# A change to a kernel

A Trainium2 kernel in Tile for eight cores. Each change is traced through the code before it is run; then its result is given, and at the end why.

## The inputs

From the reference program:

~~~python
D_MODEL = 2048
BATCH = 1
SEQ = 256
DEPTH = 2
ALPHA = (2.0 * DEPTH) ** 0.25
BETA = (8.0 * DEPTH) ** -0.25
LN_EPS = 1e-5
HEAD_DIM = 64
N_HEADS = D_MODEL // HEAD_DIM
N_KV = N_HEADS // 8
GROUP = N_HEADS // N_KV
WINDOW = 128
BLOCK = 128
QKV_DIM = (N_HEADS + 2 * N_KV) * HEAD_DIM
POOL_WINDOWS = (2, 4, 8, 16)
N_POOL_GROUPS = len(POOL_WINDOWS)
POOL_GC = D_MODEL // N_POOL_GROUPS
N_KEYS = 128
N_EXPERTS = N_KEYS * N_KEYS
PEER_HEADS = 8
PEER_TOPK = 16
PEER_DK = 128
PEER_CHUNK = 128
N_ATTN_LAYERS = (DEPTH + 1) // 2
N_POOL_LAYERS = DEPTH // 2
kernel_name = "hybrid_swa_pool_peer_deepnorm"
_drawn_inputs = setup_float32
def setup_float32(seed: int = 0) -> dict:
    key = jax.random.key(0)
    ks = jax.random.split(key, 14)
    f32 = jnp.float32
    x = jax.random.normal(ks[0], (BATCH, SEQ, D_MODEL), f32)
    w_qkv = jax.random.normal(ks[1], (N_ATTN_LAYERS, D_MODEL, QKV_DIM), f32) * D_MODEL ** -0.5
    col_scale = jnp.concatenate([jnp.ones(((N_HEADS + N_KV) * HEAD_DIM,), f32),
                                 jnp.full((N_KV * HEAD_DIM,), BETA, f32)])
    w_qkv = w_qkv * col_scale
    w_o = jax.random.normal(ks[2], (N_ATTN_LAYERS, N_HEADS * HEAD_DIM, D_MODEL), f32) * (
        (N_HEADS * HEAD_DIM) ** -0.5 * BETA)
    sinks = jax.random.normal(ks[3], (N_ATTN_LAYERS, N_HEADS), f32) * 0.5
    pool_w = jax.random.normal(ks[4], (N_POOL_LAYERS, N_POOL_GROUPS, POOL_GC, POOL_GC), f32) * (
        POOL_GC ** -0.5 * BETA)
    pool_scale = 1.0 + 0.02 * jax.random.normal(ks[5], (N_POOL_LAYERS, D_MODEL), f32)
    ln_gain = 1.0 + 0.02 * jax.random.normal(ks[6], (DEPTH, 2, D_MODEL), f32)
    ln_bias = 0.02 * jax.random.normal(ks[7], (DEPTH, 2, D_MODEL), f32)
    peer_w_query = jax.random.normal(ks[8], (DEPTH, D_MODEL, PEER_HEADS * 2 * PEER_DK), f32) * D_MODEL ** -0.5
    peer_sub_keys = jax.random.normal(ks[9], (DEPTH, PEER_HEADS, 2, N_KEYS, PEER_DK), f32) * PEER_DK ** -0.5
    peer_u = jax.random.normal(ks[10], (DEPTH, N_EXPERTS, D_MODEL), f32) * D_MODEL ** -0.5
    peer_v = jax.random.normal(ks[11], (DEPTH, N_EXPERTS, D_MODEL), f32) * (PEER_HEADS ** -0.5 * BETA)
    return {"x": x, "attn_w_qkv": w_qkv, "attn_w_o": w_o, "attn_sinks": sinks,
            "pool_w": pool_w, "pool_scale": pool_scale, "ln_gain": ln_gain, "ln_bias": ln_bias,
            "peer_w_query": peer_w_query, "peer_sub_keys": peer_sub_keys,
            "peer_u": peer_u, "peer_v": peer_v}
def setup_float32(seed=0):
    import zlib
    import numpy as np
    out = dict(_drawn_inputs(seed))
    spreads = {}
    factors = {'attn_sinks': 6.853, 'pool_scale': 18.957}
    for name, (base, spread) in spreads.items():
        noise = np.random.default_rng([zlib.crc32(name.encode()), seed]).standard_normal(out[name].shape)
        drawn = base * np.exp(spread * noise) if base else spread * noise
        out[name] = __import__('jax').numpy.asarray(drawn.astype(out[name].dtype))
    for name, factor in factors.items():
        out[name] = (out[name] * factor).astype(out[name].dtype)
    return out
def setup_inputs():
    return {k: jnp.asarray(v).astype(jnp.bfloat16) for k, v in setup_float32(0).items()}
~~~

## The kernel

This version passes the check below.

~~~python
import numpy as np
import concourse.bass as bass
from concourse import mybir
from concourse.masks import make_identity
from concourse.kernels.custom_comms.mesh import (
    tile_mesh_allgather_device,
    tile_mesh_alltoall_device,
    tile_mesh_reducescatter_device,
)
BF = mybir.dt.bfloat16
F32 = mybir.dt.float32
U32 = mybir.dt.uint32
AF = mybir.ActivationFunctionType
OP = mybir.AluOpType
AX = mybir.AxisListType
CORES = ("core_a", "core_b", "hbm")
RG = [list(range(8))]
ALPHA = float((2.0 * 2) ** 0.25)
EPS = 1e-5
NEG = -3.0e38
def input_shard_spec():
    return {
        "attn_w_o": (None, CORES, None),
        "peer_w_query": (None, None, CORES),
        "peer_sub_keys": (None, CORES, None, None, None),
        "peer_u": (None, CORES, None),
        "peer_v": (None, CORES, None),
    }
def _bias_table():
    slopes = np.array([2.0 ** (-8.0 * (h + 1) / 32) for h in range(32)], np.float32)
    q = np.arange(128)[:, None]
    s = np.arange(256)[None, :]
    dist = (q + 128 - s).astype(np.float32)
    band = (dist >= 0) & (dist < 128)
    out = np.zeros((8, 128, 4, 256), np.float32)
    import ml_dtypes
    for c in range(8):
        for par in range(2):
            for hp in range(2):
                h = 4 * c + 2 * hp + par
                out[c, :, par * 2 + hp, :] = np.where(band, -slopes[h] * dist, np.float32(-1e30))
    hi = out.astype(ml_dtypes.bfloat16)
    lo = (out - hi.astype(np.float32)).astype(ml_dtypes.bfloat16)
    return np.stack([hi, lo], axis=2)
def _band_tables():
    t = np.arange(128)
    bt = np.zeros((8, 128, 3, 128), np.float32)
    rc = np.zeros((8, 128, 2), np.float32)
    for c in range(8):
        w = (2, 4, 8, 16)[c // 2]
        tp, tt = t[:, None], t[None, :]
        win = ((tp <= tt) & (tp > tt - w)).astype(np.float32)
        cnt_a = np.minimum(t + 1, w).astype(np.float32)
        bt[c, :, 0] = win - np.diag(cnt_a)
        bt[c, :, 1] = win - np.diag(np.full(128, w, np.float32))
        bt[c, :, 2] = (tp - 128 > tt - w).astype(np.float32)
        rc[c, :, 0] = 1.0 / cnt_a
        rc[c, :, 1] = 1.0 / w
    return bt, rc
def kernel(tc, ins, outs):
    nc = tc.nc
    out = outs[0]
    bias_t = nc.inline_tensor(_bias_table(), name="bias_tab")
    bt_np, rc_np = _band_tables()
    import ml_dtypes
    bt_t = nc.inline_tensor(bt_np.astype(ml_dtypes.bfloat16), name="band_tab")
    rc_t = nc.inline_tensor(rc_np, name="rcnt_tab")
    p_ = np.arange(128)
    blk_t = nc.inline_tensor(
        ((p_[:, None] % 16) == (p_[None, :] % 16)).astype(np.float32) / 2048.0, name="blk_tab"
    )
    pid = nc.sync.partition_id()
    def bounded(v, lo, hi):
        return nc.s_assert_within(v, lo, hi, skip_runtime_bounds_check_because="partition_id is in range(8)")
    grp = bounded(pid >> 1, 0, 3)
    with (
        tc.sbuf_pool(name="per", bufs=1) as per,
        tc.psum_pool(name="pacc", bufs=4) as pacc,
        tc.psum_pool(name="ph", bufs=2) as ph,
        tc.psum_pool(name="pm", bufs=2) as pm,
    ):
        def bank(pool, shape, dt=F32, tag="b"):
            return pool.tile(shape, dt, name="ps", tag=tag)
        loads = []
        depth = [3]
        def ld(out, in_, small=False):
            d = nc.sync.dma_start(out=out, in_=in_)
            if small:
                return d
            if len(loads) >= depth[0]:
                tc.add_manual_dep(d.ins, loads[-depth[0]].ins.name,
                                  mybir.DependencyInfo(mybir.DependencyClass.Sync, mybir.DependencyReason.DATA),
                                  reason="keep the DMA queues short for the exchanges")
            loads.append(d)
            return d
        ident = per.tile([128, 128], BF, name="ident")
        make_identity(nc, ident[:])
        iotaT = per.tile([128, 128, 4], BF, name="iotaT")
        nc.gpsimd.iota(iotaT[:], pattern=[[1, 128], [0, 4]], base=0, channel_multiplier=0,
                       allow_small_or_imprecise_dtypes=True)
        iotaC = per.tile([128, 16, 16], BF, name="iotaC")
        nc.gpsimd.iota(iotaC[:], pattern=[[0, 16], [1, 16]], base=0, channel_multiplier=0,
                       allow_small_or_imprecise_dtypes=True)
        mhalf = per.tile([128, 1], F32, name="mhalf")
        nc.vector.memset(mhalf[:], -0.5)
        res = [per.tile([128, 256], F32, name=f"res{h}") for h in range(2)]
        gb = {}
        blk = per.tile([128, 128], F32, name="blk")
        bt = per.tile([128, 3, 128], BF, name="bt")
        rc = per.tile([128, 2], F32, name="rc")
        psc = per.tile([128, 256], BF, name="psc")
        pw = per.tile([128, 4, 256], BF, name="pw")
        UT = [[per.tile([128, 8, 512, 2], BF, name=f"ut{l}_{j}", tag=f"ut{j}") for j in range(4)]
              for l in range(2)]
        raws = {}
        PE_CH = (0, 1)
        def load_u(l, ch):
            raw = per.tile([128, 8, 512], BF, name="raw", tag="raw", bufs=2)[:]
            if l == 0 and ch in PE_CH:
                raw = raw.rearrange("q e f -> q (e f)").rearrange("q (e f) -> q e f", f=2048)
                for e in range(2):
                    r = 256 * ch + 128 * e
                    ld(out=raw[:, e, :], in_=ins["peer_u"][l, r:r + 128, :])
            else:
                u = ins["peer_u"][l].rearrange("(e j) (b f) -> b j e f", j=32, b=4)
                for b in range(4):
                    ld(out=raw[32 * b:32 * b + 32], in_=u[b][:, 8 * ch:8 * ch + 8, :])
            raws[l, ch] = raw
        def flip_u(l, ch, parts=(0, 1)):
            rf = raws[l, ch].bitcast(F32)
            dst = UT[l][ch // 2][:].bitcast(F32).rearrange("q c e o -> q c (e o)")
            for e4 in parts:
                o = 256 * (ch % 2) + 128 * e4
                nc.vector.transpose(
                    dst[:, :, o:o + 128].rearrange("q c (e j) -> q e c j", j=32),
                    rf[:, 4 * e4:4 * e4 + 4, :].rearrange("q e (c i) -> q e c i", i=32),
                )
        perm = {}
        def permute_u(l, ch):
            pv = UT[0][3][:].rearrange("q c e o -> q (c e o)")[:, 4096 * ch:4096 * ch + 4096].rearrange(
                "q (e c x p) -> q e c x p", e=2, c=8, p=2)
            for e in range(2):
                nc.gpsimd.tensor_copy(
                    pv[:, e].bitcast(F32).rearrange("q c (b i) o -> q c b (i o)", b=4),
                    raws[l, ch][:, e, :].bitcast(F32).rearrange("q (b c i) -> q c b i", b=4, c=8))
            perm[l, ch] = pv
        def flip_u_pe(l, ch, parts):
            for part in parts:
                e, half = part // 2, part % 2
                rv = perm[l, ch][:, e].rearrange("q c x p -> q c p x")
                pt = bank(ph, [128, 4, 2, 128], BF)
                for c in range(4):
                    for par in range(2):
                        nc.tensor.transpose(pt[:, c, par, :], rv[:, 4 * half + c, par], ident[:])
                o = 256 * (ch % 2) + 128 * e
                nc.scalar.copy(UT[l][ch // 2][:, 4 * half:4 * half + 4, o:o + 128, :],
                               pt[:].rearrange("q c p e -> q c e p"))
        def load_wq(l):
            wq = per.tile([128, 8, 2, 256], BF, name="wq", tag="wq")
            src = ins["peer_w_query"][l].rearrange("(b c i p) n -> b i c p n", b=4, c=8, i=32, p=2)
            for b in range(4):
                ld(out=wq[32 * b:32 * b + 32], in_=src[b])
            kn = per.tile([128, 2, 128], BF, name="kn", tag="kn")
            ld(out=kn[:], in_=ins["peer_sub_keys"][l, 0].rearrange("p n k -> n p k"))
            return wq, kn
        def flip_keys(kn):
            pt = bank(pm, [128, 2, 128], BF)
            for p in range(2):
                nc.tensor.transpose(pt[:, p, :], kn[:, p, :], ident[:])
            kT = per.tile([128, 2, 128], BF, name="keysT", tag="keysT")
            nc.vector.tensor_copy(kT[:], pt[:])
            return kT
        def load_gb(i, j):
            g = per.tile([128, 256], BF, name=f"g{i}{j}", tag=f"g{j}")
            b = per.tile([128, 256], BF, name=f"b{i}{j}", tag=f"b{j}")
            for dst, nm in ((g, "ln_gain"), (b, "ln_bias")):
                ld(
                    out=dst[:],
                    in_=ins[nm][i, j].rearrange("(dc f) -> dc f", f=256).unsqueeze(1).broadcast_to([8, 16, 256]),
                    small=True,
                )
            gb[i, j] = (g, b)
        def ln_steps(red, half, i, j, fin, want_f32=True):
            box = {}
            def s1():
                z = box["z"] = per.tile([128, 256], F32, name="z", tag="z")
                st = box["st"] = per.tile([128, 4], F32, name="st", tag="st", bufs=2)
                nc.vector.scalar_tensor_tensor(out=z[:], in0=res[half][:], scalar=ALPHA, in1=red[:], op0=OP.mult,
                                               op1=OP.add, accum_out=st[:, 0:1])
            def s2():
                z, st = box["z"], box["st"]
                pmn = bank(pm, [128, 2])
                nc.tensor.matmul(pmn[:, 0:1], blk[:], st[:, 0:1], start=True, stop=True)
                nc.vector.tensor_scalar(out=z[:], in0=z[:], scalar1=pmn[:, 0:1], scalar2=None, op0=OP.subtract)
                sq = box["sq"] = per.tile([128, 256], F32, name="sq", tag="sq")
                nc.vector.scalar_tensor_tensor(out=sq[:], in0=z[:], scalar=1.0, in1=z[:], op0=OP.mult,
                                               op1=OP.mult, accum_out=st[:, 1:2])
            def s3():
                z, st, sq = box["z"], box["st"], box["sq"]
                g, b = gb[i, j]
                pvr = bank(pm, [128, 2])
                nc.tensor.matmul(pvr[:, 0:1], blk[:], st[:, 1:2], start=True, stop=True)
                nc.vector.tensor_scalar(out=st[:, 2:3], in0=pvr[:, 0:1], scalar1=EPS, scalar2=None, op0=OP.add)
                nc.gpsimd.tensor_tensor(out=st[:, 3:4], in0=st[:, 2:3], in1=mhalf[:], op=OP.pow)
                nc.vector.scalar_tensor_tensor(out=sq[:], in0=z[:], scalar=st[:, 3:4], in1=g[:], op0=OP.mult,
                                               op1=OP.mult)
                xb = per.tile([128, 256], BF, name="xb", tag="xb", bufs=2)
                nc.vector.tensor_tensor(out=xb[:], in0=sq[:], in1=b[:], op=OP.add)
                fin(xb)
                if want_f32:
                    nc.gpsimd.tensor_tensor(out=res[half][:], in0=sq[:], in1=b[:], op=OP.add)
            return s1, s2, s3
        def gather_T(xb):
            xl = per.tile([128, 4, 2, 16, 2], BF, name="xl", tag="xl", bufs=2)
            nc.vector.transpose(
                xl[:].bitcast(F32).rearrange("q k d t o -> q (k d t o)"),
                xb[:].bitcast(F32),
            )
            xT = per.tile([128, 8, 4, 2, 16, 2], BF, name="xT", tag="x4", bufs=3)
            tile_mesh_allgather_device(
                tc, xT[:].rearrange("q r k d t p -> q r (k d t p)"), xl[:].rearrange("q k d t p -> q (k d t p)"),
                "R q f -> S q R f", replica_groups=RG)
            return xT
        def gather_nat(xb):
            xn = per.tile([128, 8, 256], BF, name="xn", tag="x4", bufs=3)
            tile_mesh_allgather_device(tc, xn[:], xb[:], "R (dc t) f -> S (R t) dc f",
                                       sizes=dict(dc=8, t=16), replica_groups=RG)
            return xn
        def reduce_scatter(big):
            red = per.tile([128, 256], BF, name="red", tag="red")
            tile_mesh_reducescatter_device(tc, red[:], big[:], "R (S t) (dc f) -> S (dc t) f",
                                           sizes=dict(S=8, t=16, dc=8, f=256), replica_groups=RG)
            return red
        def evac_rows(accs):
            big = per.tile([128, 2048], BF, name="big", tag="big")
            for n in range(4):
                if n % 2 == 0:
                    nc.vector.tensor_copy(big[:, 512 * n:512 * n + 512], accs[n][:])
                else:
                    nc.scalar.copy(big[:, 512 * n:512 * n + 512], accs[n][:])
            return big
        def interleave(main, side):
            for i, m in enumerate(main):
                for f in side.get(i, ()):
                    f()
                m()
            for k in sorted(side):
                if k >= len(main):
                    for f in side[k]:
                        f()
        xT_of = {}
        ENG = mybir.EngineType
        order = tc.manual_schedule(engines={ENG.PE, ENG.DVE, ENG.Activation, ENG.Pool, ENG.SP})
        order.__enter__()
        with tc.sbuf_pool(name="att", bufs=1) as att:
            xs = [att.tile([128, 2048], BF, name=f"x{h}") for h in range(2)]
            nc.scalar.dma_start(out=xs[0][:], in_=ins["x"][0, 0:128, :])
            wsrc = ins["attn_w_qkv"][0].rearrange("(k p) n -> p k n", p=128)
            wqa = att.tile([128, 16, 256], BF, name="wqa")
            for g in range(2):
                ld(out=wqa[:, 8 * g:8 * g + 8, :], in_=wsrc[:, 8 * g:8 * g + 8, bass.ds(pid * 256, 256)], small=True)
            wka = att.tile([128, 16, 128], BF, name="wka")
            ld(out=wka[:, :, 0:64], in_=wsrc[:, :, bass.ds(bounded(2048 + (pid >> 1) * 64, 2048, 2240), 64)], small=True)
            bias = att.tile([128, 2, 4, 256], BF, name="bias")
            ld(out=bias[:].rearrange("q a h s -> q (a h s)"),
               in_=bias_t[bass.ds(pid, 1)].rearrange("o q a h s -> (o q) (a h s)"), small=True)
            snk = att.tile([128, 2, 2], BF, name="snk")
            ld(out=snk[:].rearrange("q a b -> q (a b)"),
               in_=ins["attn_sinks"][:, bass.ds(pid * 4, 4)].broadcast_to([128, 4]), small=True)
            wva = att.tile([128, 16, 64], BF, name="wva")
            ld(out=wva[:], in_=wsrc[:, :, bass.ds(bounded(2304 + (pid >> 1) * 64, 2304, 2496), 64)], small=True)
            ld(out=xs[1][:], in_=ins["x"][0, 128:256, :])
            wo = att.tile([128, 2, 2048], BF, name="wo")
            wos = ins["attn_w_o"][0].rearrange("(k p) n -> p k n", p=128)
            for g in range(2):
                ld(out=wo[:, g, :], in_=wos[:, g, :])
            load_u(0, 0)
            resb = att.tile([128, 2, 256], BF, name="resb")
            for h in range(2):
                ld(out=resb[:, h, :],
                   in_=ins["x"][0, bass.ds(pid * 16 + 128 * h, 16), :].rearrange("t (dc f) -> dc t f", f=256), small=True)
            ld(out=blk[:], in_=blk_t[:], small=True)
            load_gb(0, 0)
            load_u(0, 1)
            wq0, kn0 = load_wq(0)
            warm = att.tile([128, 2], BF, name="warm")
            nc.vector.memset(warm[:], 0.0)
            warmed = att.tile([128, 8, 2], BF, name="warmed")
            tile_mesh_allgather_device(tc, warmed[:], warm[:], "R q f -> S q R f", replica_groups=RG)
            wexp = att.tile([128, 1], F32, name="wexp")
            nc.scalar.activation(wexp[:], mhalf[:], AF.Exp)
            xT = [att.tile([128, 16, 128], BF, name=f"xTa{h}") for h in range(2)]
            def flip_x(h, pool):
                for g in range(2):
                    pt = bank(pool, [128, 8, 128], BF)
                    for k in range(8):
                        nc.tensor.transpose(pt[:, k, :], xs[h][:, 128 * (8 * g + k):128 * (8 * g + k) + 128], ident[:])
                    if g == h:
                        nc.vector.tensor_copy(xT[h][:, 8 * g:8 * g + 8, :], pt[:])
                    else:
                        nc.scalar.copy(xT[h][:, 8 * g:8 * g + 8, :], pt[:])
            snf = att.tile([128, 4], F32, name="snf")
            qT = [att.tile([128, 2, 128], BF, name=f"qT{h}") for h in range(2)]
            kT = att.tile([128, 256], BF, name="kTa")
            vv = att.tile([128, 2, 128], BF, name="vv")
            def att_q(h):
                pq = bank(pacc, [128, 2, 128])
                for m in range(2):
                    for k in range(16):
                        nc.tensor.matmul(pq[:, m, :], wqa[:, k, 128 * m:128 * m + 128], xT[h][:, k, :], start=k == 0, stop=k == 15)
                nc.scalar.mul(qT[h][:], pq[:], 0.125)
            def att_k(h):
                pk = bank(pacc, [128, 128])
                for k in range(16):
                    nc.tensor.matmul(pk[:], wka[:, k, :], xT[h][:, k, :],
                                     start=k == 0, stop=k == 15)
                nc.vector.tensor_copy(kT[:, 128 * h:128 * h + 128], pk[:])
            def att_v(h):
                pv = bank(pacc, [128, 128])
                for k in range(16):
                    nc.tensor.matmul(pv[:], xT[h][:, k, :], wva[:, k, :].unsqueeze(1).broadcast_to([128, 2, 64]),
                                     start=k == 0, stop=k == 15)
                nc.scalar.copy(vv[:, h, :], pv[:])
            box = {}
            def scores(h):
                W = 128 * (h + 1)
                s0 = 256 - W
                sc = att.tile([128, 4, W], F32, name=f"sc{h}")
                mx = att.tile([128, 6, 4], F32, name=f"mx{h}")
                pss = []
                for par in range(2):
                    ps = bank(pm, [128, 2, W])
                    for hl in range(2):
                        nc.tensor.matmul(ps[:], ident[:], bias[:, hl, 2 * par:2 * par + 2, s0:256], start=hl == 0, stop=False)
                    for hp in range(2):
                        nc.tensor.matmul(ps[:, hp, :], qT[h][64 * par:64 * par + 64, hp, :],
                                         kT[64 * par:64 * par + 64, 0:W], start=False, stop=hp == 1)
                    nc.vector.tensor_reduce(out=mx[:, 0, 2 * par:2 * par + 2], in_=ps[:], axis=AX.X, op=OP.max)
                    pss.append(ps)
                nc.vector.tensor_tensor(out=mx[:, 0, :], in0=mx[:, 0, :], in1=snf[:], op=OP.max)
                nc.vector.tensor_scalar(out=mx[:, 1, :], in0=mx[:, 0, :], scalar1=-1.0, scalar2=None, op0=OP.mult)
                nc.vector.tensor_tensor(out=mx[:, 2, :], in0=snf[:], in1=mx[:, 0, :], op=OP.subtract)
                box[h] = (sc, mx, pss)
            def exps(h):
                sc, mx, pss = box[h]
                for s in range(4):
                    nc.scalar.activation(sc[:, s, :], pss[s // 2][:, s % 2, :], AF.Exp, bias=mx[:, 1, s:s + 1],
                                         accum_out=mx[:, 3, s:s + 1])
                nc.scalar.activation(mx[:, 4, :], mx[:, 2, :], AF.Exp)
            def norm(h):
                W = 128 * (h + 1)
                sc, mx, pss = box[h]
                nc.vector.tensor_tensor(out=mx[:, 3, :], in0=mx[:, 3, :], in1=mx[:, 4, :], op=OP.add)
                nc.vector.reciprocal(mx[:, 5, :], mx[:, 3, :])
                pb = att.tile([128, 4, W], BF, name=f"pb{h}")
                for s in range(4):
                    if h == 0:
                        nc.vector.tensor_scalar(out=pb[:, s, :], in0=sc[:, s, :], scalar1=mx[:, 5, s:s + 1],
                                                scalar2=None, op0=OP.mult)
                    else:
                        nc.scalar.mul(pb[:, s, :], sc[:, s, :], mx[:, 5, s:s + 1])
                box["pb", h] = pb
            def probs(h):
                pb = box["pb", h]
                pT = box["pT", h] = att.tile([128, h + 1, 4, 128], BF, name=f"pT{h}")
                pt = bank(pm, [128, h + 1, 4, 128], BF)
                for blkk in range(h + 1):
                    for s in range(4):
                        nc.tensor.transpose(pt[:, blkk, s, :], pb[:, s, 128 * blkk:128 * blkk + 128], ident[:])
                nc.scalar.copy(pT[:], pt[:])
            def heads(h):
                pT = box["pT", h]
                po = bank(pm, [128, 4, 128])
                for blkk in range(h + 1):
                    nc.tensor.matmul(po[:], vv[:, blkk, :], pT[:, blkk], start=blkk == 0, stop=blkk == h)
                oT = box["oT", h] = att.tile([128, 2, 128], BF, name=f"oT{h}")
                nc.vector.tensor_copy(oT[0:64], po[0:64, 0:2, :])
                nc.scalar.copy(oT[64:128], po[64:128, 2:4, :])
            reds = {}
            def att_out(h):
                oT = box["oT", h]
                accs = []
                for n in range(4):
                    a = bank(pacc, [128, 512])
                    for hp in range(2):
                        nc.tensor.matmul(a[:], oT[:, hp, :], wo[:, hp, 512 * n:512 * n + 512], start=hp == 0, stop=hp == 1)
                    accs.append(a)
                reds[h] = reduce_scatter(evac_rows(accs))
            def fin_T(l, h):
                def f(xb):
                    xT_of[l, h] = gather_T(xb)
                return f
            flip_x(0, pm)
            att_q(0)
            nc.vector.tensor_copy(wka[:, :, 64:128], wka[:, :, 0:64])
            att_k(0)
            nc.vector.tensor_copy(snf[:].rearrange("q (par hp) -> q par hp", hp=2), snk[:].rearrange("q hp par -> q par hp"))
            scores(0)
            exps(0)
            norm(0)
            att_v(0)
            probs(0)
            flip_x(1, ph)
            heads(0)
            att_q(1)
            permute_u(0, 0)
            load_u(0, 2)
            att_out(0)
            permute_u(0, 1)
            load_u(0, 3)
            lnA = ln_steps(reds[0], 0, 0, 0, fin_T(0, 0))
            att_k(1)
            att_v(1)
            flip_u_pe(0, 0, (0, 1))
            scores(1)
            exps(1)
            flip_u_pe(0, 0, (2, 3))
            norm(1)
            for h in range(2):
                nc.gpsimd.tensor_copy(res[h][:], resb[:, h, :])
            lnA[0]()
            lnA[1]()
            flip_u_pe(0, 1, (0,))
            lnA[2]()
            probs(1)
            flip_u_pe(0, 1, (1, 2))
            flip_u(0, 2)
            load_u(0, 4)
            heads(1)
            flip_u_pe(0, 1, (3,))
            att_out(1)
            keysT0 = flip_keys(kn0)
            lnB = ln_steps(reds[1], 1, 0, 0, fin_T(0, 1))
            flip_u(0, 3)
            load_u(0, 5)
        with tc.sbuf_pool(name="vp", bufs=1, reuse_waits="tile") as vp:
            V = [[vp.tile([128, 2048], BF, name=f"v{l}_{n}", tag=f"v{n}") for n in range(16)] for l in range(2)]
            def load_v(l):
                for n in range(16):
                    for e in range(2):
                        ld(out=V[l][n][:, 1024 * e:1024 * e + 1024],
                           in_=ins["peer_v"][l, 128 * n:128 * n + 128, 1024 * e:1024 * e + 1024])
            class Route:
                def __init__(self, l, h, wq, keysT):
                    self.l, self.h, self.wq, self.keysT = l, h, wq, keysT
                def qs(self):
                    xT = xT_of[self.l, self.h]
                    pq = bank(pm, [128, 2, 128])
                    for p in range(2):
                        for k in range(16):
                            c, par = k // 2, k % 2
                            nc.tensor.matmul(pq[:, p, :], self.wq[:, c, par, 128 * p:128 * p + 128],
                                             xT[:, :, c % 4, c // 4, :, par], start=k == 0, stop=k == 15)
                    qs = per.tile([128, 2, 128], BF, name="qs", tag="qs", bufs=2)
                    nc.scalar.copy(qs[:], pq[:])
                    ps = self.ps = bank(pm, [128, 2, 128])
                    for p in range(2):
                        nc.tensor.matmul(ps[:, p, :], qs[:, p, :], self.keysT[:, p, :], start=True, stop=True)
                def top1(self):
                    ps = self.ps
                    sv = self.sv = per.tile([128, 2, 16], F32, name="sv", tag="sv", bufs=2)
                    si = self.si = per.tile([128, 2, 16], U32, name="si", tag="si", bufs=2)
                    w = per.tile([128, 2, 128], F32, name="w", tag="w", bufs=1)
                    for p in range(2):
                        nc.vector.max(out=sv[:, p, 0:8], in_=ps[:, p, :])
                        nc.vector.match_replace(out=w[:, p, :], in_to_replace=sv[:, p, 0:8], in_values=ps[:, p, :], imm_value=NEG)
                        nc.vector.max(out=sv[:, p, 8:16], in_=w[:, p, :])
                        nc.vector.max_index(out=si[:, p, 0:8], in_max=sv[:, p, 0:8], in_values=ps[:, p, :])
                        nc.vector.max_index(out=si[:, p, 8:16], in_max=sv[:, p, 8:16], in_values=w[:, p, :])
                def top2(self):
                    sv, si = self.sv, self.si
                    cd = per.tile([128, 256], F32, name="cd", tag="cd", bufs=1)
                    nc.vector.tensor_tensor(
                        out=cd[:].rearrange("q (a b) -> q a b", b=16),
                        in0=sv[:, 0, :].unsqueeze(2).broadcast_to([128, 16, 16]),
                        in1=sv[:, 1, :].unsqueeze(1).broadcast_to([128, 16, 16]), op=OP.add)
                    bst = per.tile([128, 20], F32, name="bst", tag="bst", bufs=2)
                    pos = per.tile([128, 16], U32, name="pos", tag="pos", bufs=2)
                    cd2 = per.tile([128, 256], F32, name="cd2", tag="w", bufs=1)
                    nc.vector.max(out=bst[:, 0:8], in_=cd[:])
                    nc.vector.match_replace(out=cd2[:], in_to_replace=bst[:, 0:8], in_values=cd[:], imm_value=NEG)
                    nc.vector.max(out=bst[:, 8:16], in_=cd2[:])
                    nc.vector.tensor_scalar(out=bst[:, 16:17], in0=bst[:, 0:1], scalar1=-1.0, scalar2=None, op0=OP.mult)
                    ex = per.tile([128, 16], F32, name="ex", tag="ex", bufs=2)
                    nc.scalar.activation(ex[:], bst[:, 0:16], AF.Exp, bias=bst[:, 16:17], accum_out=bst[:, 17:18])
                    nc.vector.max_index(out=pos[:, 0:8], in_max=bst[:, 0:8], in_values=cd[:])
                    nc.vector.max_index(out=pos[:, 8:16], in_max=bst[:, 8:16], in_values=cd2[:])
                    ij = per.tile([128, 2, 16], U32, name="ij", tag="ij", bufs=2)
                    nc.vector.tensor_scalar(out=ij[:, 0, :], in0=pos[:], scalar1=4, scalar2=None, op0=OP.logical_shift_right)
                    nc.vector.tensor_scalar(out=ij[:, 1, :], in0=pos[:], scalar1=15, scalar2=None, op0=OP.bitwise_and)
                    ijb = per.tile([128, 2, 2, 16], BF, name="ijb", tag="ijb", bufs=2)
                    nc.vector.tensor_copy(ijb[:, 0], ij[:])
                    nc.vector.tensor_copy(ijb[:, 1], si[:])
                    eq = per.tile([128, 2, 16, 16], BF, name="eq", tag="eq", bufs=1)
                    nc.vector.tensor_tensor(out=eq[:], in0=iotaC[:].unsqueeze(1).broadcast_to([128, 2, 16, 16]),
                                            in1=ijb[:, 0].unsqueeze(3).broadcast_to([128, 2, 16, 16]), op=OP.is_equal)
                    nc.vector.tensor_tensor(out=eq[:], in0=eq[:],
                                            in1=ijb[:, 1].unsqueeze(2).broadcast_to([128, 2, 16, 16]), op=OP.mult)
                    pk = self.pk = per.tile([128, 48], BF, name="pk", tag="pk", bufs=2)
                    with nc.allow_low_precision("one-hot sums of integers up to 127 are exact in bf16"):
                        nc.vector.tensor_reduce(out=pk[:, 0:32].rearrange("q (p k) -> q p k", k=16), in_=eq[:], axis=AX.X, op=OP.add)
                    nc.vector.reciprocal(bst[:, 18:19], bst[:, 17:18])
                    nc.vector.tensor_scalar(out=pk[:, 32:48], in0=ex[:], scalar1=bst[:, 18:19], scalar2=None, op0=OP.mult)
                def picks(self):
                    pp = bank(pm, [48, 128], BF)
                    nc.tensor.transpose(pp[:], self.pk[:], ident[:])
                    pks = per.tile([48, 128], BF, name="pks", tag="pks", bufs=2)
                    nc.vector.tensor_copy(pks[:], pp[:])
                    pr = self.pr = per.tile([128, 3, 16], BF, name="pr", tag="pr", bufs=2)
                    tile_mesh_alltoall_device(tc, pr[:], pks[:], "R (x k) (S t) -> S (R k) x t",
                                              sizes=dict(x=3, k=16, S=8, t=16), replica_groups=RG)
                def g(self, tg, pool):
                    pr = self.pr
                    if tg == 0:
                        self.Gs = per.tile([128, 8, 16, 16], BF, name="Gs", tag="big")
                    Gs = self.Gs
                    o1 = per.tile([128, 128, 4], BF, name="o1", tag="o1")
                    o2 = per.tile([128, 128, 4], BF, name="o2", tag="o2")
                    sl = slice(4 * tg, 4 * tg + 4)
                    nc.vector.tensor_tensor(out=o1[:], in0=iotaT[:], in1=pr[:, 0, sl].unsqueeze(1).broadcast_to([128, 128, 4]), op=OP.is_equal)
                    nc.vector.tensor_tensor(out=o2[:], in0=iotaT[:], in1=pr[:, 1, sl].unsqueeze(1).broadcast_to([128, 128, 4]), op=OP.is_equal)
                    nc.vector.tensor_tensor(out=o2[:], in0=o2[:], in1=pr[:, 2, sl].unsqueeze(1).broadcast_to([128, 128, 4]), op=OP.mult)
                    pg = bank(pool, [128, 4, 128])
                    for t in range(4):
                        nc.tensor.matmul(pg[:, t, :], o2[:, :, t], o1[:, :, t], start=True, stop=True)
                    dst = Gs[:, :, :, 4 * tg:4 * tg + 4].rearrange("q s n t -> q (s n) t")
                    nc.scalar.copy(dst, pg[:].rearrange("q t n -> q n t"))
                    if tg == 3:
                        G = self.G = per.tile([128, 8, 16, 16], BF, name="G", tag="G")
                        tile_mesh_alltoall_device(tc, G[:].rearrange("q r n t -> q r (n t)"),
                                                  Gs[:].rearrange("q s n t -> q s (n t)"), replica_groups=RG)
            class Experts:
                def __init__(self, l, h, r):
                    self.l, self.h, self.r = l, h, r
                    self.a = None
                def h_piece(self, n, now=False):
                    xT = xT_of[self.l, self.h]
                    if n == 0:
                        self.a = per.tile([128, 16, 128], BF, name="a", tag="a", bufs=2)
                    n4, nn = n // 4, n % 4
                    if nn == 0:
                        self.hp = bank(ph, [128, 4, 128])
                    for k in range(16):
                        c, par = k // 2, k % 2
                        nc.tensor.matmul(self.hp[:, nn, :], UT[self.l][n4][:, c, 128 * nn:128 * nn + 128, par],
                                         xT[:, :, c % 4, c // 4, :, par], start=k == 0, stop=k == 15)
                    if nn == 3:
                        nc.scalar.activation(self.a[:, 4 * n4:4 * n4 + 4, :], self.hp[:], AF.Gelu)
                        if now:
                            self.apply(n4)
                def apply(self, n4):
                    G = self.r.G
                    av = self.a[:, 4 * n4:4 * n4 + 4, :].rearrange("q n (r t) -> q n r t", t=16)
                    nc.vector.tensor_tensor(out=av, in0=av,
                                            in1=G[:, :, 4 * n4:4 * n4 + 4, :].rearrange("q r n t -> q n r t"), op=OP.mult)
                def v_piece(self, n):
                    if n == 0:
                        self.accs = [bank(pacc, [128, 512]) for _ in range(4)]
                    for d in range(4):
                        nc.tensor.matmul(self.accs[d][:], self.a[:, n, :], V[self.l][n][:, 512 * d:512 * d + 512],
                                         start=n == 0, stop=n == 15)
                def fin(self):
                    return reduce_scatter(evac_rows(self.accs))
                def hs(self, now=False):
                    return [lambda n=n: self.h_piece(n, now) for n in range(16)]
                def vs(self):
                    return [lambda n=n: self.v_piece(n) for n in range(16)]
            xnat = [None, None]
            xg = [None, None]
            def fin_nat(h):
                def f(xb):
                    xnat[h] = gather_nat(xb)
                return f
            gp = bounded(nc.vector.partition_id() >> 1, 0, 3)
            pbox = {}
            def pool1(h):
                xg[h] = per.tile([128, 512], BF, name=f"xg{h}")
                nc.vector.tensor_copy(xg[h][:], xnat[h][:].rearrange("q a b -> q (a b)")[:, bass.ds(gp * 512, 512)])
                pmx = bank(ph, [128, 4, 128])
                for k in range(4):
                    nc.tensor.matmul(pmx[:, k, :], xg[h][:, 128 * k:128 * k + 128], bt[:, h, :], start=True, stop=h == 0)
                    if h == 1:
                        nc.tensor.matmul(pmx[:, k, :], xg[0][:, 128 * k:128 * k + 128], bt[:, 2, :], start=False, stop=True)
                mT = pbox[h] = per.tile([128, 4, 128], BF, name="mT", tag="mT")
                nc.scalar.copy(mT[:], pmx[:])
            def pool2(h):
                mT = pbox[h]
                py = bank(pm, [128, 256])
                for k in range(4):
                    nc.tensor.matmul(py[:], mT[:, k, :], pw[:, k, :], start=k == 0, stop=k == 3)
                yb = per.tile([128, 256], BF, name="yb", tag="yb")
                nc.vector.scalar_tensor_tensor(out=yb[:], in0=py[:], scalar=rc[:, h:h + 1], in1=psc[:], op0=OP.mult, op1=OP.mult)
                yr = per.tile([128, 256], BF, name="yr", tag="yr")
                tile_mesh_alltoall_device(tc, yr[:], yb[:], "R (S t) f -> S (R t) f", sizes=dict(S=8, t=16), replica_groups=RG)
                lnp[h] = ln_steps(yr, h, 1, 0, fin_T(1, h))
            lnp = {}
            lnv = {}
            lnf = {}
            def store(h):
                def f(xb):
                    xo = gather_nat(xb)
                    nc.sync.dma_start(out=out[0, 128 * h:128 * h + 128, :], in_=xo[:].rearrange("q a b -> q (a b)"))
                return f
            rA = Route(0, 0, wq0, keysT0)
            rB = Route(0, 1, wq0, keysT0)
            eA = Experts(0, 0, rA)
            eB = Experts(0, 1, rB)
            def small_loads():
                load_gb(0, 1)
                ld(out=bt[:], in_=bt_t[bass.ds(pid, 1)].rearrange("o p a t -> (o p) a t"), small=True)
                ld(out=rc[:], in_=rc_t[bass.ds(pid, 1)].rearrange("o p a -> (o p) a"), small=True)
                ld(out=psc[:], in_=ins["pool_scale"][:, bass.ds(pid * 256, 256)].broadcast_to([128, 256]), small=True)
                ld(
                    out=pw[:],
                    in_=ins["pool_w"][0, bass.ds(grp, 1), :, bass.ds(bounded((pid & 1) * 256, 0, 256), 256)]
                    .rearrange("o (k p) n -> p (o k) n", p=128))
            def fu(l, ch, nxt=None):
                def f():
                    flip_u(l, ch)
                    if nxt is not None:
                        load_u(l, nxt)
                return f
            hA, hB = eA.hs(), eB.hs()
            nx = {}
            def next_wq():
                nx["wq"], nx["kn"] = load_wq(1)
            rA.qs()
            rA.top1()
            flip_u(0, 4)
            load_u(0, 6)
            interleave(hA[:12], {
                6: [lnB[0], fu(0, 5, 7), lambda: load_v(0), small_loads],
                8: [lnB[1]],
                9: [lnB[2], rA.top2],
            })
            rB.qs()
            interleave(hB[:8], {
                0: [fu(0, 6)],
                1: [rA.picks, rB.top1],
                3: [lambda: rA.g(0, pacc)],
                4: [lambda: rA.g(1, pacc)],
                6: [lambda: rA.g(2, pacc)],
                7: [lambda: rA.g(3, pacc), fu(0, 7)],
            })
            interleave(hA[12:], {
                2: [rB.top2, next_wq, lambda: load_u(1, 0), lambda: load_u(1, 1)],
            })
            for n4 in range(4):
                eA.apply(n4)
            interleave(eA.vs(), {
                3: [rB.picks],
                6: [lambda: rB.g(0, pm)],
                8: [lambda: rB.g(1, pm)],
                10: [lambda: rB.g(2, pm)],
                12: [lambda: rB.g(3, pm), fu(1, 0, 2)],
                13: [fu(1, 1, 3), lambda: nx.__setitem__("keysT", flip_keys(nx["kn"]))],
                15: [fu(1, 2, 4)],
            })
            redA = eA.fin()
            lnv[0] = ln_steps(redA, 0, 0, 1, fin_nat(0))
            eB.apply(0)
            eB.apply(1)
            interleave(hB[8:], {
                5: [lambda: load_gb(1, 0)],
                7: [lnv[0][0], fu(1, 3, 5)],
            })
            eB.apply(2)
            eB.apply(3)
            interleave(eB.vs(), {
                0: [lnv[0][1]],
                2: [lnv[0][2], fu(1, 4, 6)],
                5: [lambda: pool1(0)],
                7: [lambda: pool2(0), fu(1, 5, 7)],
                11: [lambda: lnp[0][0]()],
                12: [lambda: lnp[0][1]()],
                14: [lambda: lnp[0][2](), fu(1, 6), lambda: load_gb(1, 1)],
            })
            redB = eB.fin()
            lnv[1] = ln_steps(redB, 1, 0, 1, fin_nat(1))
            load_v(1)
            rA = Route(1, 0, nx["wq"], nx["keysT"])
            rB = Route(1, 1, nx["wq"], nx["keysT"])
            eA = Experts(1, 0, rA)
            eB = Experts(1, 1, rB)
            rA.qs()
            rA.top1()
            rA.top2()
            flip_u(1, 7)
            interleave(eA.hs(), {
                9: [rA.picks, lnv[1][0]],
                10: [lnv[1][1]],
                12: [lnv[1][2]],
                13: [lambda: rA.g(0, pacc), lambda: rA.g(1, pacc)],
                15: [lambda: rA.g(2, pacc), lambda: rA.g(3, pacc)],
            })
            for n4 in range(4):
                eA.apply(n4)
            interleave(eA.vs(), {
                1: [lambda: pool1(1)],
                3: [lambda: pool2(1)],
                8: [lambda: lnp[1][0]()],
                9: [lambda: lnp[1][1]()],
                11: [lambda: lnp[1][2]()],
            })
            redA = eA.fin()
            lnf[0] = ln_steps(redA, 0, 1, 1, store(0), want_f32=False)
            rB.qs()
            rB.top1()
            rB.top2()
            interleave(eB.hs(), {
                9: [rB.picks],
                13: [lambda: rB.g(0, pacc), lambda: rB.g(1, pacc)],
                15: [lambda: rB.g(2, pacc), lambda: rB.g(3, pacc)],
            })
            for n4 in range(4):
                eB.apply(n4)
            interleave(eB.vs(), {
                2: [lnf[0][0]],
                4: [lnf[0][1]],
                6: [lnf[0][2]],
            })
            redB = eB.fin()
            for f in ln_steps(redB, 1, 1, 1, store(1), want_f32=False):
                f()
            order.__exit__(None, None, None)
~~~

## The check

Each version is built for the chip and then run in the instruction-level simulator with its race detector on. The run must end, and the outputs must be finite and agree with the reference within bounds. A version can fail by a data race, a semaphore race, a deadlock, NaN or inf, wrong values, a read of memory that it has not written, or a refusal by the build. The simulator fills memory that was never written with NaN and refuses most reads of bytes that still belong to an earlier tile. Tile gives a tile its slot at its first write; tiles of one tag take their slots in the order in which the code first writes them, while other ready work may be reordered; a deadlock over slots is found when the kernel is built.

## Change 1, to the kernel above

~~~diff
--- before.py
+++ after.py
@@ -624,6 +624,10 @@
             nx = {}
             def next_wq():
                 nx["wq"], nx["kn"] = load_wq(1)
+            def next_keys():
+                nx["keysT"] = flip_keys(nx["kn"])
+            def ev(out_, e, l, h, j, fin, **kw):
+                out_[h] = ln_steps(e.fin(), h, l, j, fin, **kw)
             rA.qs()
             rA.top1()
             flip_u(0, 4)
@@ -643,74 +647,73 @@
                 7: [lambda: rA.g(3, pacc), fu(0, 7)],
             })
             interleave(hA[12:], {
-                2: [rB.top2, next_wq, lambda: load_u(1, 0), lambda: load_u(1, 1)],
-            })
-            for n4 in range(4):
-                eA.apply(n4)
+                0: [next_wq, lambda: load_u(1, 0), lambda: load_u(1, 1)],
+                3: [lambda: eA.apply(0), lambda: eA.apply(1), lambda: eA.apply(2)],
+            })
+            eA.apply(3)
             interleave(eA.vs(), {
-                3: [rB.picks],
-                6: [lambda: rB.g(0, pm)],
-                8: [lambda: rB.g(1, pm)],
-                10: [lambda: rB.g(2, pm)],
-                12: [lambda: rB.g(3, pm), fu(1, 0, 2)],
-                13: [fu(1, 1, 3), lambda: nx.__setitem__("keysT", flip_keys(nx["kn"]))],
-                15: [fu(1, 2, 4)],
-            })
-            redA = eA.fin()
-            lnv[0] = ln_steps(redA, 0, 0, 1, fin_nat(0))
-            eB.apply(0)
-            eB.apply(1)
+                0: [rB.top2],
+                6: [rB.picks],
+                9: [lambda: rB.g(0, pm)],
+                11: [lambda: rB.g(1, pm)],
+                13: [lambda: rB.g(2, pm)],
+                15: [lambda: rB.g(3, pm)],
+            })
+            ev(lnv, eA, 0, 0, 1, fin_nat(0))
             interleave(hB[8:], {
-                5: [lambda: load_gb(1, 0)],
-                7: [lnv[0][0], fu(1, 3, 5)],
+                3: [fu(1, 0, 2)],
+                5: [lambda: eB.apply(0), lambda: eB.apply(1), lnv[0][0]],
+                6: [lnv[0][1]],
+                7: [fu(1, 1, 3), lnv[0][2]],
             })
             eB.apply(2)
             eB.apply(3)
+            r1 = []
+            def route1():
+                r1.append(Route(1, 0, nx["wq"], nx["keysT"]))
+                r1.append(Route(1, 1, nx["wq"], nx["keysT"]))
+                r1[0].qs()
             interleave(eB.vs(), {
-                0: [lnv[0][1]],
-                2: [lnv[0][2], fu(1, 4, 6)],
-                5: [lambda: pool1(0)],
-                7: [lambda: pool2(0), fu(1, 5, 7)],
-                11: [lambda: lnp[0][0]()],
-                12: [lambda: lnp[0][1]()],
-                14: [lambda: lnp[0][2](), fu(1, 6), lambda: load_gb(1, 1)],
-            })
-            redB = eB.fin()
-            lnv[1] = ln_steps(redB, 1, 0, 1, fin_nat(1))
+                1: [fu(1, 2, 4), lambda: load_gb(1, 0), next_keys],
+                3: [lambda: pool1(0)],
+                5: [lambda: pool2(0), fu(1, 3, 5)],
+                8: [lambda: lnp[0][0](), lambda: lnp[0][1]()],
+                10: [lambda: lnp[0][2](), fu(1, 4, 6)],
+                14: [route1, lambda: r1[0].top1()],
+            })
+            ev(lnv, eB, 0, 1, 1, fin_nat(1))
+            flip_u(1, 5)
+            load_u(1, 7)
             load_v(1)
-            rA = Route(1, 0, nx["wq"], nx["keysT"])
-            rB = Route(1, 1, nx["wq"], nx["keysT"])
+            load_gb(1, 1)
+            rA, rB = r1
             eA = Experts(1, 0, rA)
             eB = Experts(1, 1, rB)
-            rA.qs()
-            rA.top1()
             rA.top2()
-            flip_u(1, 7)
             interleave(eA.hs(), {
-                9: [rA.picks, lnv[1][0]],
-                10: [lnv[1][1]],
-                12: [lnv[1][2]],
-                13: [lambda: rA.g(0, pacc), lambda: rA.g(1, pacc)],
-                15: [lambda: rA.g(2, pacc), lambda: rA.g(3, pacc)],
-            })
-            for n4 in range(4):
-                eA.apply(n4)
+                4: [rA.picks, fu(1, 6)],
+                5: [lnv[1][0]],
+                6: [lnv[1][1], fu(1, 7)],
+                8: [lnv[1][2], lambda: rA.g(0, pacc)],
+                10: [lambda: rA.g(1, pacc)],
+                12: [lambda: rA.g(2, pacc)],
+                14: [lambda: rA.g(3, pacc)],
+            })
             interleave(eA.vs(), {
-                1: [lambda: pool1(1)],
-                3: [lambda: pool2(1)],
-                8: [lambda: lnp[1][0]()],
-                9: [lambda: lnp[1][1]()],
-                11: [lambda: lnp[1][2]()],
-            })
-            redA = eA.fin()
-            lnf[0] = ln_steps(redA, 0, 1, 1, store(0), want_f32=False)
-            rB.qs()
-            rB.top1()
-            rB.top2()
+                0: [lambda: eA.apply(0), lambda: eA.apply(1), lambda: eA.apply(2), lambda: eA.apply(3),
+                    lambda: pool1(1)],
+                2: [lambda: pool2(1)],
+                5: [lambda: lnp[1][0](), lambda: lnp[1][1]()],
+                7: [lambda: lnp[1][2]()],
+                11: [rB.qs, rB.top1, rB.top2],
+            })
+            ev(lnf, eA, 1, 0, 1, store(0), want_f32=False)
             interleave(eB.hs(), {
-                9: [rB.picks],
-                13: [lambda: rB.g(0, pacc), lambda: rB.g(1, pacc)],
-                15: [lambda: rB.g(2, pacc), lambda: rB.g(3, pacc)],
+                4: [rB.picks],
+                7: [lambda: rB.g(0, pacc)],
+                9: [lambda: rB.g(1, pacc)],
+                11: [lambda: rB.g(2, pacc)],
+                13: [lambda: rB.g(3, pacc)],
             })
             for n4 in range(4):
                 eB.apply(n4)
~~~

### Trace

1. Hunks in order.
 - New helpers `next_keys` and `ev`: tags keysT and big, then `reduce_scatter` into red.
 - `hA[12:]`: `next_wq` and two `load_u` move to trip 0 (tags wq, kn, raw); `eA.apply(0..2)` move before piece 15 (tags a, G).
 - First `eA.vs()`: `rB.top2` moves in, `rB.picks` and the four `rB.g` move later (pm banks, o1, o2, Gs, G); the layer-1 flips leave.
 - `hB[8:]`: flips of chunks 0 and 1, `eB.apply(0/1)`, all three `lnv[0]` steps (z, sq, st, x4).
 - First `eB.vs()`: flips 2 to 4, `load_gb(1, 0)`, `next_keys`, pool steps, `lnp[0]`, and `route1` with `top1`.
 - Afterwards: `flip_u(1, 5)`, `load_u(1, 7)`, `load_v(1)`, `load_gb(1, 1)`, `rA, rB = r1`.
 - Layer 1: `eA.hs()` gets flips 6 and 7 and `lnv[1]`; `eA.vs()` gets the applies, the pool steps and `rB.qs/top1/top2`; `eB.hs()` gets earlier picks and g.

2. Arguments of `ev(out_, e, l, h, j, fin)`. It calls `ln_steps(e.fin(), h, l, j, fin)`, whose order is red, half, i, j. `ev(lnv, eB, 0, 1, 1, ...)` gives half 1, i 0, j 1, as the removed line had. `ev(lnf, eA, 1, 0, 1, ...)` gives half 0, i 1, j 1, and passes `want_f32=False` on. The indices agree.

3. Are the apply calls late enough? In `hA[12:]` trip 3 runs before piece 15; pieces 0 to 11 have written `a[:, 0:12]`, and `rA.G` was set by `rA.g(3, pacc)` at `hB[:8]` trip 7. `apply(3)` follows piece 15, whose Gelu writes columns 12 to 15. In `hB[8:]`, trip 5 applies groups 0 and 1, from pieces 0 to 7, and `rB.G` exists since `eA.vs` trip 15. In layer 1 the four applies run at trip 0 of `eA.vs` before `v_piece(0)`, after `rA.g(3)` at `eA.hs` trip 14. Every factor has a producer ahead of it.

4. Tags G and big, one slot each. `rB.g(3, pm)` writes G at `eA.vs` trip 15, after `eA.apply(3)`, the last reader of rA's G. Gs and `big` share a tag: `rB.g(0)` at trip 9 begins Gs, the exchange at trip 15 reads it, then `ev` runs `evac_rows`. The big write waits for that exchange only, which needs nothing after it. In layer 1 `rA.g(0)` at `eA.hs` trip 8 comes after eB's reduce-scatter, and `rB.g(0)` at `eB.hs` trip 7 after eA's. No cycle.

5. PSUM. pacc has four slots, all held by accs during `vs`. The g calls inside the layer-0 `eA.vs` use pm; those passing pacc sit in `hs` loops, after `ev` has evacuated. pm has two: at `eB.vs` trip 14 `qs` takes pq and then ps; pq is freed by `nc.scalar.copy(qs[:], pq[:])`, and ps by `top1`, the very next callback. `pool1` takes a ph bank at trips where no hp is still unfilled. Could a third pm tile be wanted while ps is held? Nothing stands between `route1` and `top1`; for `rB.qs` at trip 11 the same holds.

6. raw (two slots) and ut. Chunks 0 and 1 of layer 1 load at `hA[12:]` trip 0, after `fu(0, 7)` at `hB[:8]` trip 7. Then flip 0/load 2, flip 1/load 3, flip 2/load 4, flip 3/load 5, flip 4/load 6, flip 5/load 7, flip 6, flip 7: each load follows the flip that frees its slot. Flips 0 and 1 write ut0 during `hB[8:]`, whose pieces 8 to 15 read ut2 and ut3; ut0's layer-0 readers, pieces 0 to 3 of both halves, are past. Flips 4 and 5 write ut2 after all of hB. Flips 6 and 7 write ut3 at `eA.hs` trips 4 and 6, before piece 12 reads it. The last chunk is in time.

7. wq, kn, keysT. `rB.qs` precedes `hB[:8]`, so wq0 and keysT0 have no later reader when `load_wq(1)` and `next_keys` write. `next_keys` at `eB.vs` trip 1 sets the key that `route1` reads at trip 14. `route1` also needs `xT_of[1, 0]`, set by `lnp[0][2]` at trip 10. `rB.qs` at layer-1 `eA.vs` trip 11 needs `xT_of[1, 1]`, set at trip 7. Rebinding `rA, rB` comes after the layer-0 lambdas ran.

8. x4, three slots. Sequence: xT(0,0), xT(0,1), xn(0) at `hB[8:]` trip 7, xT(1,0) at `eB.vs` trip 10, xn(1) at `eA.hs` trip 8, xT(1,1) at `eA.vs` trip 7, then the stores. xT(1,0) can use the slot of xT(0,0), done since hA. xn(1) can use xT(0,1)'s, done since hB. xT(1,1) can use xn(0)'s, whose reader `pool1(0)` copied it to xg. The first store finds xT(1,0) done, since eA's pieces and `rA.qs` precede. At most three are live.

9. LayerNorm tags z, sq and red. The chains run `lnv[0]` (trips 5, 6, 7), `lnp[0]` (8, 10), `lnv[1]` (5, 6, 8), `lnp[1]` (5, 7), `lnf[0]` (2, 4, 6): none starts before the previous third step. red from `ev(lnv, eB)` follows `lnv[0][0]`, and red from `ev(lnf, eA)` follows `lnv[1][0]`.

10. `load_gb(1, 1)` writes tag g1 on SP before `lnv[1][2]` reads `gb[0, 1]`, at `eA.hs` trip 8. Does the SP queue block something which that read needs? The DMA must wait for the release of the old tile. Its inputs come from `ev(lnv, eB)`, issued earlier, from DVE and PE work, and from a later Pool step. Behind the load, the printed SP work begins with `store`, long after; `load_u(1, 7)` and `load_v(1)` stand ahead. Which engine the imported exchanges issue from is not printed, but the preceding order put this load even before eB's reduce-scatter and all of `load_v(1)`, so the move loosens the wait. `load_gb(1, 0)` reuses g0 after `lnB[2]`.

11. `load_v(1)`: `eB.vs` has ended in program order, so V's slots release. Its `depth` dependencies point backwards to earlier loads. sv, si and pk (two slots): `r1[0].top1` takes rA's layer-0 pair, read last in `rA.top2`; `rB.top1` takes rB's, read last in `rB.top2` at `eA.vs` trip 0. The w tag serves top1 and then top2's cd2 in turn.

12. No new tile size or operand form appears, so legality is unchanged. The riskiest new access is `route1` under `eB.vs` trip 14, closed by `lnp[0][2]` at trip 10 and `next_keys` at trip 1; next is `load_gb(1, 1)`, with nothing needed queued behind it. The forecast is a pass, the residual risk lying in the exchange helpers, whose code is left out.

Verdict before the run: it passes the check (chance of passing: 84 in 100).

### Result

The version passed the check.

## Why change 1 passed

A near version deadlocked:

~~~text
concourse.bass_interp.DeadlockException: Deadlock detected!
Tile g11_1849 (needed by I-1851, InstDMACopy from kernel.py::87) is waiting for a slot of tag 'g1' of pool 'per' (bufs=1); all of that tag's slots are held by g01_892.
If the tiles on a line above must be live at the same time, raise bufs= for their tag or give some of them another tag.
Core 0, ins I-1852, InstDMACopy from kernel.py::87 deadlocked waiting for instruction I-1851, InstDMACopy from kernel.py::87 to start in instruction I-1852
Core 0, ins I-1943, InstDMACopy from kernel.py::87 deadlocked waiting for instruction I-1852, InstDMACopy from kernel.py::87 to start in instruction I-1943
[cut]
~~~

From that version to this one:

~~~diff
--- before.py
+++ after.py
@@ -679,5 +679,5 @@
                 5: [lambda: pool2(0), fu(1, 3, 5)],
                 8: [lambda: lnp[0][0](), lambda: lnp[0][1]()],
-                10: [lambda: lnp[0][2](), fu(1, 4, 6), lambda: load_gb(1, 1)],
+                10: [lambda: lnp[0][2](), fu(1, 4, 6)],
                 14: [route1, lambda: r1[0].top1()],
             })
@@ -686,4 +686,5 @@
             load_u(1, 7)
             load_v(1)
+            load_gb(1, 1)
             rA, rB = r1
             eA = Experts(1, 0, rA)
~~~

The easiest place to break is `load_gb(1, 1)`. Tag `g1` has one slot, held by `gb[0, 1]` until `lnv[1][2]` reads it at layer-1 `eA.hs()` trip 8.

SP and DVE are under `manual_schedule`. In this version `flip_u(1, 7)` runs at trip 6, ahead of `lnv[1][2]` on DVE, and it needs the raw tile from `load_u(1, 7)`. The code therefore requires that load to stand ahead of `load_gb(1, 1)` on SP. It does: `load_u(1, 7)`, `load_v(1)`, then `load_gb(1, 1)`.

The near version issued `load_gb(1, 1)` at `eB.vs` trip 10, in front of `load_u(1, 7)`. Its message names `g11_1849` waiting for the `g1` slot held by `g01_892`, with I-1852 behind I-1851 and I-1943 behind I-1852. I-1943 is likely `load_u(1, 7)`; the message does not name it, and the rest is cut. The cycle read from the code is: load of `g11`, release of `g01`, `lnv[1][2]`, `flip_u(1, 7)`, `load_u(1, 7)`, load of `g11`.

The earlier passing kernel also issued this load early, at `eB.vs` trip 14. There `fu(1, 5, 7)` had already put `load_u(1, 7)` on SP at trip 7.

On a chip. No chip run of this version is shown, and a pass in the simulator leaves that open.

The trace in hindsight. Step 10 decided it: it asked whether SP holds something the release of `g1` needs and found `load_u(1, 7)` and `load_v(1)` ahead. It did not name the link, `flip_u(1, 7)` standing before `lnv[1][2]` on DVE, and step 12 ranked `route1` above this place.

Step 5 is false in one phrase: the g calls passing pacc sit "in hs loops, after `ev` has evacuated". The four `rA.g` calls in `hB[:8]` precede every `ev`; the earlier pacc tiles there are those of `att_out(1)`. Step 11 also lists pk with sv and si, but pk is written in `top2` and read last in `picks` (`hB[:8]` trip 1 for rA, `eA.vs` trip 6 for rB in layer 0); both reads still precede the reuse.

The doubt about the engine of the imported exchanges rested on left-out lines. The pass settles that the build finds no slot cycle in this order.

To carry over. When a load into a one-slot tag moves on a manually ordered queue, find the last reader of the old tile, list what stands before that reader on its own engine, and check that no load those instructions need is queued behind the moved one.
